# A change to a kernel

A Trainium2 kernel in Tile for eight cores. Each change is traced through the code before it is run; then its result is given, and at the end why.

## The inputs

From the reference program:

~~~python
D_MODEL = 1024
BATCH = 1
SEQ = 256
DEPTH = 1
N_MIXERS = 2
EPS = 1e-5
CONV_WIDTH = 31
CONF_INNER = D_MODEL
SSM_EXPAND = 2
D_INNER = SSM_EXPAND * D_MODEL
SSM_HEAD_DIM = 64
SSM_HEADS = D_INNER // SSM_HEAD_DIM
SSM_GROUPS = 8
SSM_STATE = 128
SSM_CONV = 4
SSD_CHUNK = 128
SSM_CONV_DIM = D_INNER + 2 * SSM_GROUPS * SSM_STATE
SSM_IN_WIDTH = 2 * D_INNER + 2 * SSM_GROUPS * SSM_STATE + SSM_HEADS
N_EXPERTS = 32
TOP_K = 4
D_FF = D_MODEL
SWIGLU_LIMIT = 7.0
SWIGLU_ALPHA = 1.702
MOE_BLOCK = 256
kernel_name = 'hybrid_conformer_mamba2_moe_adaln'
~~~

The reference program's inputs, by name, type and shape, before any split over the cores:

~~~text
x: bfloat16 [1, 256, 1024]
c: bfloat16 [1, 1024]
ada_w: bfloat16 [1, 1024, 6144]
ada_b: bfloat16 [1, 6144]
mix_norm_g: bfloat16 [1, 1024]
ffn_norm_g: bfloat16 [1, 1024]
conf_pw1_w: bfloat16 [1, 1024, 2048]
conf_pw1_b: bfloat16 [1, 2048]
conf_dw_w: bfloat16 [1, 31, 1024]
conf_dw_b: bfloat16 [1, 1024]
conf_ln_g: bfloat16 [1, 1024]
conf_ln_b: bfloat16 [1, 1024]
conf_pw2_w: bfloat16 [1, 1024, 1024]
conf_pw2_b: bfloat16 [1, 1024]
ssm_in_w: bfloat16 [0, 1024, 6176]
ssm_conv_w: bfloat16 [0, 4, 4096]
ssm_conv_b: bfloat16 [0, 4096]
ssm_dt_bias: bfloat16 [0, 32]
ssm_a_log: bfloat16 [0, 32]
ssm_d: bfloat16 [0, 32]
ssm_norm_g: bfloat16 [0, 2048]
ssm_out_w: bfloat16 [0, 2048, 1024]
router_w: bfloat16 [1, 1024, 32]
router_b: bfloat16 [1, 32]
exp_w1: bfloat16 [1, 32, 1024, 2048]
exp_b1: bfloat16 [1, 32, 2048]
exp_w2: bfloat16 [1, 32, 1024, 1024]
exp_b2: bfloat16 [1, 32, 1024]
final_norm_g: bfloat16 [1024]
~~~

## The kernel

This version passes the check below. Parts that the changes do not touch are left out, as marked.

~~~python
from concourse import mybir, bass
from concourse.dve_ops import TENSOR_MUL_SAT, TENSOR_TENSOR_REDUCE
from concourse.masks import make_identity
BF = mybir.dt.bfloat16
F32 = mybir.dt.float32
I32 = mybir.dt.int32
ACTF = mybir.ActivationFunctionType
ALU = mybir.AluOpType
AX = mybir.AxisListType
EPS = 1e-5
GROUPS = [list(range(8))]
def input_shard_spec():
    s8 = ("core_a", "core_b", "hbm")
    return {
        "ada_w": (None, None, s8),
        "ada_b": (None, s8),
        "conf_dw_w": (None, None, s8),
        "conf_dw_b": (None, s8),
        "conf_ln_g": (None, s8),
        "conf_ln_b": (None, s8),
        "conf_pw2_w": (None, s8, None),
        "exp_w1": (None, s8, None, None),
# ... lines 23 to 26 left out
def kernel(tc, ins, outs):
    nc = tc.nc
    sync_dep = mybir.DependencyInfo(mybir.DependencyClass.Sync, mybir.DependencyReason.DATA)
    nosync_dep = mybir.DependencyInfo(mybir.DependencyClass.NoSync, mybir.DependencyReason.DATA)
    stream = []
    def stream_load(dst, src, depth=4):
        d = nc.sync.dma_start(out=dst, in_=src)
        if len(stream) >= depth:
            tc.add_manual_dep(d.ins, stream[-depth].ins.name, sync_dep, reason="bounded stream")
        stream.append(d)
        return d
    def exchange(name, out_ap, in_ap, repeat=None, rearrange=None, **sizes):
        with tc.collective(replica_groups=GROUPS, shared_outs=[out_ap], sems=1, stream=name) as cc:
            (recv,) = cc.sems
            kw = {"repeat": repeat} if repeat else {"rearrange": rearrange}
            if sizes:
                kw["sizes"] = sizes
            inc = cc.remote_dma_broadcast_einops(out_ap, in_ap, remote_sem=recv, **kw)
            cc.wait_inc(recv, inc, acquire=[out_ap])
    ins = {k: v[tuple(slice(None) for _ in v.shape)] for k, v in ins.items()}
    x = ins["x"][0]
    out = outs[0][0]
    w1, w2 = ins["exp_w1"][0], ins["exp_w2"][0]
    from contextlib import ExitStack
    ordered = {mybir.EngineType.PE, mybir.EngineType.DVE, mybir.EngineType.Activation}
    with ExitStack() as es:
        es.enter_context(tc.manual_schedule(engines=ordered))
        const = es.enter_context(tc.sbuf_pool(name="const", bufs=1))
        wpool = es.enter_context(tc.sbuf_pool(name="wpool", bufs=1))
        early = tc.sbuf_pool(name="early", bufs=1)
        ep = early.__enter__()
        psE_cm = tc.psum_pool(name="psE", bufs=1)
        psE = psE_cm.__enter__()
        warm = ep.tile([128, 256], BF, name="warm")
        nc.vector.memset(warm[:], 0.0)
        rows = ep.tile([128, 128], BF, name="rows")
        nc.vector.memset(rows[:], 0.0)
        ones = const.tile([128, 128], BF, name="ones")
        nc.vector.memset(ones[:], 1.0)
        ident = const.tile([128, 128], BF, name="ident")
        make_identity(nc, ident[:])
        wtanh = ep.tile([128, 1], F32, name="wtanh")
        nc.scalar.activation(wtanh[:], warm[:, 0:1], ACTF.Tanh)
        pid_sp = nc.sync.partition_id()
        pid_dve = nc.vector.partition_id()
        c_sb = ep.tile([128, 8], BF, name="c_sb")
        nc.sync.dma_start(out=c_sb[:], in_=ins["c"][0].rearrange("(p k) -> p k", k=8))
        ada_sb = [const.tile([128, 2, 768], BF, name=f"ada{i}", tag=f"t{5 + i}") for i in range(4)]
        adav = ins["ada_w"][0].rearrange("(p k) f -> p k f", k=8)
        x_sb = const.tile([128, 2, 1024], BF, name="x_sb", tag="t3")
        for i in range(4):
# ... lines 78 to 81 left out
        th = ep.tile([128, 8], F32, name="th")
        nc.scalar.activation(th[:], c_sb[:], ACTF.Tanh, scale=0.5)
        adab = ep.tile([1, 768], BF, name="adab")
        d = nc.scalar.dma_start(out=adab[:], in_=ins["ada_b"])
        tc.add_manual_dep(d.ins, stream[-1].ins.name, nosync_dep, reason="the larger loads go first")
        nc.scalar.dma_start(out=rows[0:31, :], in_=ins["conf_dw_w"][0])
        nc.scalar.dma_start(out=rows[31:32, :], in_=ins["conf_dw_b"])
        pid_act = nc.scalar.partition_id()
        nc.scalar.dma_start(out=rows[34:36, :], in_=ins["conf_pw1_b"].rearrange("o (g c) -> (o g) c", g=2)[:, bass.ds(pid_act * 128, 128)])
        nc.gpsimd.dma_start(out=rows[36:44, :], in_=ins["mix_norm_g"].rearrange("o (k p) -> (o k) p", p=128))
        nc.gpsimd.dma_start(out=rows[44:108, :], in_=ins["exp_b1"][0].rearrange("e (j p) -> (e j) p", p=128))
        nc.gpsimd.dma_start(out=rows[32:33, :], in_=ins["conf_ln_g"])
        nc.gpsimd.dma_start(out=rows[33:34, :], in_=ins["conf_ln_b"])
        pw1 = const.tile([128, 8, 2, 128], BF, name="pw1", tag="t4")
        for g in (1, 0):
            src = ins["conf_pw1_w"][0][:, bass.ds(pid_sp * 128 + 1024 * g, 128)].rearrange("(k p) c -> p k c", p=128)
            for k in range(0, 8, 4):
                stream_load(pw1[:, k:k + 4, g, :], src[:, k:k + 4, :])
        pw2 = ep.tile([128, 1024], BF, name="pw2")
        stream_load(pw2[:], ins["conf_pw2_w"][0])
        w1t = [[None] * 4 for _ in range(4)]
        w2t = [[] for _ in range(4)]
        def load_w1(e, c):
            src = w1[e].rearrange("(k p) (g c f) -> p k g c f", p=128, g=2, c=4)
            a = wpool.tile([128, 8, 2, 256], BF, name="wp", bufs=12)
            for k in range(0, 8, 4):
                for g in range(2):
                    stream_load(a[:, k:k + 4, g, :], src[:, k:k + 4, g, c, :])
            w1t[e][c] = a
        def load_w2(e, lo, n):
            src = w2[e].rearrange("(k p) f -> p k f", p=128)
            b = wpool.tile([128, 8, n], BF, name="wp", bufs=12)
            step = 1024 // n
            for k in range(0, 8, step):
                stream_load(b[:, k:k + step, :], src[:, k:k + step, lo:lo + n])
            w2t[e].append((b, lo, n))
# ... lines 118 to 133 left out
        mhalf = const.tile([128, 1], F32, name="mhalf")
        nc.gpsimd.memset(mhalf[:], -0.5)
        FT = const.tile([128, 2, 32], BF, name="FT")
        nc.gpsimd.memset(FT[:], 0.0)
        inv32 = ep.tile([32, 128], BF, name="inv32")
        nc.gpsimd.memset(inv32[:], 1.0 / 32)
        invd = ep.tile([128, 1], BF, name="invd")
        nc.gpsimd.memset(invd[:], 1.0 / 1024)
        onesf = ep.tile([1, 32], F32, name="onesf")
        nc.gpsimd.memset(onesf[:], 1.0)
        upad = ep.tile([128, 286], BF, name="upad")
        nc.gpsimd.memset(upad[:, 0:30], 0.0)
        qrows = ep.tile([4, 3, 256], BF, name="qrows")
        for i, k in enumerate(("conf_pw2_b", "ffn_norm_g")):
            nc.gpsimd.dma_start(out=qrows[:, i, :], in_=ins[k].rearrange("o (q c) -> (o q) c", q=4))
        nc.gpsimd.dma_start(out=qrows[:, 2, :], in_=ins["final_norm_g"].rearrange("(q c) -> q c", q=4))
        rw = ep.tile([128, 8, 32], BF, name="rw")
        nc.gpsimd.dma_start(out=rw[:], in_=ins["router_w"][0].rearrange("(a p) e -> p a e", p=128))
        rb = ep.tile([1, 32], BF, name="rb")
        nc.gpsimd.dma_start(out=rb[:], in_=ins["router_b"])
        b2 = const.tile([4, 1024], BF, name="b2")
        nc.gpsimd.dma_start(out=b2[:], in_=ins["exp_b2"][0])
        tri = ep.tile([128, 128], BF, name="tri")
        nc.gpsimd.affine_select(out=tri[:], in_=ones[:], pattern=[[1, 128]], compare_op=ALU.is_gt, fill=0.0,
                                base=0, channel_multiplier=-1)
        iota = ep.tile([128, 256], F32, name="iota", tag="f2")
        nc.gpsimd.iota(iota[:], pattern=[[1, 256]], base=1, channel_multiplier=0, allow_small_or_imprecise_dtypes=True)
        iotab = ep.tile([128, 256], BF, name="iotab")
        nc.gpsimd.tensor_copy(iotab[:], iota[:])
        def keep_warm(n, tag):
            ps_w = psE.tile([128, 256], F32, name="ps_w", tag=tag)
            for _ in range(n):
                nc.tensor.matmul(ps_w[:], warm[:, 0:128], warm[:], start=True, stop=True)
        keep_warm(18, "b2")
        ca = ep.tile([128, 8], F32, name="ca")
        nc.vector.scalar_tensor_tensor(ca[:], th[:], 1.0, c_sb[:], op0=ALU.add, op1=ALU.mult)
        cab = ep.tile([128, 8, 32], BF, name="cab")
        nc.vector.tensor_scalar(cab[:], ca[:].unsqueeze(2).to_broadcast([128, 8, 32]), 0.5, None, op0=ALU.mult)
        identf = ep.tile([128, 128], F32, name="identf")
        nc.vector.tensor_copy(identf[:], ident[:])
        E4 = ep.tile([4, 128], BF, name="E4")
        nc.vector.tensor_copy(E4[:].rearrange("a (q i) -> a q i", i=32), ident[0:4, 0:4].unsqueeze(2).to_broadcast([4, 4, 32]))
        F16 = ep.tile([128, 16], F32, name="F16")
        nc.vector.tensor_reduce(F16[:], ident[:].rearrange("a (r p) -> a p r", p=16), axis=AX.X, op=ALU.add)
        for t in range(2):
            nc.vector.tensor_copy(FT[:, t, 16 * t:16 * t + 16], F16[:])
        rmask = ep.tile([128, 1], F32, name="rmask")
        nc.vector.tensor_reduce(rmask[:], ident[:, bass.ds(pid_dve * 16, 16)], axis=AX.X, op=ALU.add)
        ST = ep.tile([128, 2, 32], BF, name="ST")
        nc.vector.tensor_scalar(ST[:], FT[:], rmask[:, 0:1], None, op0=ALU.mult)
        I32s = ep.tile([128, 32], F32, name="I32s")
        nc.vector.tensor_reduce(I32s[:], ident[:].rearrange("a (q c) -> a c q", c=32), axis=AX.X, op=ALU.add)
        Ssum = const.tile([128, 128], F32, name="Ssum")
        nc.vector.tensor_scalar(Ssum[:].rearrange("a (q c) -> a q c", c=32), I32s[:].unsqueeze(1).to_broadcast([128, 4, 32]),
                                1.0 / 1024, None, op0=ALU.mult)
        ps_mod = [psE.tile([32, 384], F32, name=f"ps_mod{i}", tag=f"b{i}") for i in range(2)]
        ps_rows = psE.tile([128, 128], BF, name="ps_rows", tag="b4")
        for k in range(8):
            if k == 6:
                nc.tensor.transpose(ps_rows[:], rows[:], ident[:])
                for i in range(2):
                    nc.tensor.matmul(ps_mod[i][:], ones[0:1, 0:32], adab[:, 384 * i:384 * i + 384], start=False, stop=False)
            for i in range(2):
                nc.tensor.matmul(ps_mod[i][:], cab[:, k, :], ada_sb[k // 2][:, k % 2, 384 * i:384 * i + 384],
                                 start=(k == 0), stop=(k == 7))
        ssx = ep.tile([128, 2], F32, name="ssx")
        junk = ep.tile([128, 1024], BF, name="junk")
        junk2 = ep.tile([128, 1024], BF, name="junk2", tag="g")
# ... lines 202 to 204 left out
        rx = ep.tile([128, 2], F32, name="rx")
        nc.vector.tensor_scalar(ssx[:], ssx[:], EPS, None, op0=ALU.add)
        nc.gpsimd.tensor_tensor(rx[:], ssx[:], mhalf[:].to_broadcast([128, 2]), op=ALU.pow)
        xn = const.tile([128, 2, 1024], BF, name="xn", tag="t0")
        nc.vector.tensor_scalar(xn[:, 0, :], x_sb[:, 0, :], rx[:, 0:1], None, op0=ALU.mult)
        nc.vector.tensor_scalar(xn[:, 1, :], x_sb[:, 1, :], rx[:, 1:2], None, op0=ALU.mult)
        cols = const.tile([128, 128], F32, name="cols")
        nc.vector.tensor_copy(cols[:], ps_rows[:])
        for e in range(4):
            up_b = cols[:, 52 + 16 * e:60 + 16 * e]
            nc.gpsimd.tensor_scalar(up_b, up_b, 1.0, None, op0=ALU.add)
        hcol = ep.tile([128, 36], F32, name="hcol")
        nc.vector.tensor_scalar(hcol[:], cols[:, 0:36], 0.5, None, op0=ALU.mult)
        bgh, lgh, lbh = hcol[:, 35:36], hcol[:, 32:33], hcol[:, 33:34]
        diag = const.tile([128, 31, 128], BF, name="diag", tag="big")
        def diag_dve(lo, hi):
            for k in range(lo, hi):
                nc.vector.tensor_scalar(diag[:, k, :], ident[:], hcol[:, k:k + 1], None, op0=ALU.mult)
        def diag_pool(lo, hi):
            for k in range(lo, hi):
                nc.gpsimd.tensor_scalar(diag[:, k, :], ident[:], hcol[:, k:k + 1], None, op0=ALU.mult)
        def diag_act(lo, hi):
            for k in range(lo, hi):
                nc.scalar.activation(diag[:, k, :], ident[:], ACTF.Copy, scale=hcol[:, k:k + 1])
        xnT = const.tile([128, 8, 256], BF, name="xnT", tag="t1")
        pts = [psE.tile([128, 4, 256], BF, name="pt", tag=f"b{2 + kk}") for kk in range(2)]
        for k in range(8):
            for t in range(2):
                nc.tensor.transpose(pts[k // 4][:, k % 4, 128 * t:128 * t + 128], xn[:, t, 128 * k:128 * k + 128], ident[:])
        mod_src = ep.tile([32, 768], BF, name="mod_src")
        nc.vector.tensor_copy(mod_src[:, 0:384], ps_mod[0][:])
        nc.scalar.copy(mod_src[:, 384:768], ps_mod[1][:])
        modb = ep.tile([32, 8, 768], BF, name="modb")
        exchange("x0", modb[:], mod_src[:], repeat="R p f -> S p R f")
        modf = modb[:].rearrange("p r f -> p (r f)")
        nc.vector.tensor_copy(xnT[:, 0:4, :], pts[0][:])
        nc.scalar.copy(xnT[:, 4:8, :], pts[1][:])
        diag_act(23, 25)
        diag_dve(8, 23)
        diag_pool(25, 31)
        ps_q = [psE.tile([128, 512], F32, name=f"ps_q{i}", tag=f"b{5 + i}") for i in range(2)]
        nc.tensor.matmul(ps_q[0][:], E4[:], qrows[:, 0:2, :], start=True, stop=True)
        nc.tensor.matmul(ps_q[1][:, 0:256], E4[:], qrows[:, 2, :], start=True, stop=True)
        qb = ep.tile([128, 2, 256], F32, name="qb")
        fgq = const.tile([128, 256], F32, name="fgq")
        nc.scalar.copy(qb[:], ps_q[0][:])
        nc.scalar.copy(fgq[:], ps_q[1][:, 0:256])
        ps_f = psE.tile([128, 256], F32, name="ps_f", tag="b4")
        for q in range(4):
            for t in range(2):
                nc.tensor.matmul(ps_f[32 * q:32 * q + 32, :], ST[:, t, :], x_sb[:, t, 256 * q:256 * q + 256],
                                 start=(t == 0), stop=False, tile_position=(0, 32 * q), skip_group_check=True)
        keep_warm(12, "b0")
        ps_mix = psE.tile([128, 512], F32, name="ps_mix", tag="b7")
        ps_col = ps_mix[:, 256:280]
        for n in range(16):
            nc.tensor.matmul(ps_col[:, n:n + 1], modf[:, 128 * n:128 * n + 128], inv32[:, 0:1], start=True, stop=True)
        for n in range(8):
            nc.tensor.matmul(ps_col[:, 16 + n:17 + n], modf[:, 3072 + 128 * n:3200 + 128 * n], inv32[:, 0:1], start=True, stop=True)
        scol = ep.tile([128, 8], F32, name="scol")
        nc.vector.scalar_tensor_tensor(scol[:], ps_col[:, 8:16], 1.0, cols[:, 36:44], op0=ALU.add, op1=ALU.mult)
        shcol = ep.tile([128, 16], F32, name="shcol")
        nc.vector.tensor_copy(shcol[:, 0:8], ps_col[:, 0:8])
        hT = const.tile([128, 8, 256], BF, name="hT", tag="t2")
        for k in range(8):
            if k not in (2, 5, 7):
                nc.vector.tensor_scalar(hT[:, k, :], xnT[:, k, :], scol[:, k:k + 1], shcol[:, k:k + 1], op0=ALU.mult, op1=ALU.add)
            else:
                nc.scalar.activation(hT[:, k, :], xnT[:, k, :], ACTF.Identity, scale=scol[:, k:k + 1], bias=shcol[:, k:k + 1])
        keep_warm(4, "b6")
        ps_ag = [psE.tile([128, 256], F32, name=f"ps_ag{i}", tag=f"b{i}") for i in range(2)]
        for k in range(8):
            for g in (1, 0):
                nc.tensor.matmul(ps_ag[g][:], pw1[:, k, g, :], hT[:, k, :], start=(k == 0), stop=(k == 7))
        nc.vector.tensor_copy(shcol[:, 8:16], ps_col[:, 16:24])
        tg = ep.tile([128, 256], F32, name="tg", tag="f0")
        nc.scalar.activation(tg[:], ps_ag[1][:], ACTF.Tanh, scale=0.5, bias=bgh)
        av = ep.tile([128, 256], F32, name="av", tag="f1")
        nc.vector.tensor_scalar(av[:], ps_ag[0][:], cols[:, 34:35], None, op0=ALU.add)
        nc.vector.scalar_tensor_tensor(upad[:, 30:286], tg[:], 1.0, av[:], op0=ALU.add, op1=ALU.mult)
        ps_m = [psE.tile([128, 2, 256], F32, name=f"ps_m{i}", tag=f"b{5 + i}") for i in range(2)]
        for v, base in enumerate((2048, 3072, 4096)):
            for q in range(4):
                nc.tensor.matmul(ps_m[v // 2][32 * q:32 * q + 32, v % 2, :], inv32[:, 0:32],
                                 modf[:, base + 256 * q:base + 256 * q + 256], start=True, stop=True,
                                 tile_position=(0, 32 * q), skip_group_check=True)
        keep_warm(5, "b3")
        mq = ep.tile([128, 3, 256], F32, name="mq")
        nc.scalar.copy(mq[:, 0:2, :], ps_m[0][:])
        nc.scalar.copy(mq[:, 2, :], ps_m[1][:, 0, :])
        g1q, sh2q, sc2q = (mq[:, i, :] for i in range(3))
        ps_cv = psE.tile([128, 256], F32, name="ps_cv", tag="b2")
        for k in range(8, 31):
            nc.tensor.matmul(ps_cv[:], diag[:, k, :], upad[:, k:k + 256], start=(k == 8), stop=(k == 30))
        acc = [ep.tile([128, 256], F32, name=f"acc{i}", tag=t) for i, t in enumerate(("f0", "f1"))]
        nc.vector.tensor_scalar(acc[0][:], upad[:, 0:256], hcol[:, 0:1], cols[:, 31:32], op0=ALU.mult, op1=ALU.add)
        for k in range(1, 8):
            nc.vector.scalar_tensor_tensor(acc[k % 2][:], upad[:, k:k + 256], hcol[:, k:k + 1], acc[(k + 1) % 2][:],
                                           op0=ALU.mult, op1=ALU.add)
        u = ep.tile([128, 256], BF, name="u")
        usq = ep.tile([128, 256], BF, name="usq")
        nc.vector.tensor_tensor(u[:], ps_cv[:], acc[1][:], op=ALU.add)
        nc.vector.tensor_tensor(usq[:], u[:], u[:], op=ALU.mult)
        g2r = ep.tile([4, 1024], F32, name="g2r")
        g2c = const.tile([128, 8], F32, name="g2c")
        ps_g2c = ps_mix[:, 352:360]
        for n in range(8):
            nc.tensor.matmul(ps_g2c[:, n:n + 1], modf[:, 5120 + 128 * n:5248 + 128 * n], inv32[:, 0:1], start=True, stop=True)
        pw2g = ep.tile([128, 1024], BF, name="pw2g", tag="g")
        def gate_rows(h):
            ps_g1 = psE.tile([128, 512], F32, name="ps_g1", tag="b5")
            nc.tensor.matmul(ps_g1[:], inv32[:], modf[:, 2048 + 512 * h:2560 + 512 * h], start=True, stop=True)
            ps_g2 = psE.tile([4, 512], F32, name="ps_g2", tag="b6")
            nc.tensor.matmul(ps_g2[:], inv32[:, 0:4], modf[:, 5120 + 512 * h:5632 + 512 * h], start=True, stop=True)
            return ps_g1, ps_g2
        def gate_rows_out(h, ps_g1, ps_g2):
            nc.vector.scalar_tensor_tensor(pw2g[:, 512 * h:512 * h + 512], ps_g1[:], 0.5, pw2[:, 512 * h:512 * h + 512],
                                           op0=ALU.mult, op1=ALU.mult)
            nc.scalar.copy(g2r[:, 512 * h:512 * h + 512], ps_g2[:])
        gr = gate_rows(0)
        ps_st = psE.tile([128, 4], F32, name="ps_st", tag="b3")
# ... lines 326 to 328 left out
        st_src = ep.tile([128, 4], F32, name="st_src")
        nc.vector.tensor_copy(st_src[:], ps_st[:])
        st_all = ep.tile([128, 8, 4], F32, name="st_all")
        exchange("x1", st_all[:], st_src[:], repeat="R p f -> S p R f")
        ps_uT = psE.tile([128, 2, 128], BF, name="ps_uT", tag="b1")
        for t in range(2):
            nc.tensor.transpose(ps_uT[:, t, :], u[:, 128 * t:128 * t + 128], ident[:])
        rwf = ep.tile([128, 8, 32], F32, name="rwf")
        nc.vector.tensor_copy(rwf[:], rw[:])
        rbf = ep.tile([1, 32], F32, name="rbf")
        nc.vector.tensor_copy(rbf[:], rb[:])
        sh2b = ep.tile([128, 8, 32], F32, name="sh2b")
        nc.vector.tensor_copy(sh2b[:], shcol[:, 8:16].unsqueeze(2).to_broadcast([128, 8, 32]))
        a2q = ep.tile([128, 256], F32, name="a2q")
        nc.vector.scalar_tensor_tensor(a2q[:], sc2q, 1.0, qb[:, 1, :], op0=ALU.add, op1=ALU.mult)
        xb = ep.tile([128, 256], F32, name="xb", tag="f3")
        nc.vector.tensor_tensor(xb[:], g1q, qb[:, 0, :], op=ALU.mult)
        gate_rows_out(0, *gr)
        gr = gate_rows(1)
        gate_rows_out(1, *gr)
        nc.scalar.copy(g2c[:], ps_g2c)
        ps_C = ps_mix[0:32, 288:320]
        nc.tensor.matmul(ps_C, onesf[:], rbf[:], start=True, stop=False)
        for k in range(8):
            nc.tensor.matmul(ps_C, sh2b[:, k, :], rwf[:, k, :], start=False, stop=(k == 7))
        Crow = ep.tile([32, 32], F32, name="Crow")
        nc.scalar.copy(Crow[:], ps_C)
        xbh = ep.tile([128, 2, 256], BF, name="xbh", tag="f0")
        nc.scalar.copy(xbh[:, 0, :], xb[:])
        keep_warm(8, "b3")
        mv = ep.tile([128, 4], F32, name="mv")
        nc.vector.tensor_reduce(mv[:], st_all[:].rearrange("p r v -> p v r"), axis=AX.X, op=ALU.add)
        nvar = ep.tile([128, 2], F32, name="nvar")
        nc.vector.scalar_tensor_tensor(nvar[:], mv[:, 0:2], -1.0, mv[:, 0:2], op0=ALU.mult, op1=ALU.mult)
        var = ep.tile([128, 2], F32, name="var")
        nc.vector.scalar_tensor_tensor(var[:], nvar[:], EPS, mv[:, 2:4], op0=ALU.add, op1=ALU.add)
        rstd = ep.tile([128, 2], F32, name="rstd")
        nc.vector.tensor_scalar(var[:], var[:], EPS, None, op0=ALU.max)
        nc.gpsimd.tensor_tensor(rstd[:], var[:], mhalf[:].to_broadcast([128, 2]), op=ALU.pow)
        un = ep.tile([128, 2, 128], BF, name="un")
        ps_un = [psE.tile([128, 256], BF, name=f"ps_un{i}", tag=f"b{2 - 2 * i}") for i in range(2)]
        for t in range(2):
            nc.vector.tensor_scalar(un[:, t, :], ps_uT[:, t, :], mv[:, t:t + 1], rstd[:, t:t + 1], op0=ALU.subtract, op1=ALU.mult)
            for i in range(2):
                nc.tensor.transpose(ps_un[i][:, 128 * t:128 * t + 128], un[:, t, :], ident[:])
        keep_warm(5, "b3")
        tz = ep.tile([128, 256], F32, name="tz", tag="f1")
        nc.scalar.activation(tz[:], ps_un[0][:], ACTF.Tanh, scale=lgh, bias=lbh)
        z = ep.tile([128, 256], F32, name="z", tag="f4")
        nc.vector.tensor_scalar(z[:], ps_un[1][:], cols[:, 32:33], cols[:, 33:34], op0=ALU.mult, op1=ALU.add)
        vT = ep.tile([128, 256], BF, name="vT")
        nc.vector.scalar_tensor_tensor(vT[:], tz[:], 1.0, z[:], op0=ALU.add, op1=ALU.mult)
        nc.vector.tensor_tensor(xbh[:, 1, :], xb[:], xbh[:, 0, :], op=ALU.subtract)
        yp = const.tile([128, 2, 1024], BF, name="yp", tag="t0")
        for t in range(2):
            for h in range(2):
                ps_y = psE.tile([128, 512], F32, name="ps_y", tag=f"b{2 * t + h}")
# ... lines 386 to 388 left out
                else:
                    nc.scalar.copy(yp[:, t, 512 * h:512 * h + 512], ps_y[:])
        yr = const.tile([128, 2, 1024], BF, name="yr", tag="big")
        exchange("x2", yr[:], yp[:], rearrange="R (S p) t f -> S (R p) t f", S=8, p=16)
        for v in range(2):
            nc.tensor.matmul(ps_f[:], ident[:], xbh[:, v, :], start=False, stop=False, skip_group_check=True)
        act = [const.tile([128, 8, 256], BF, name="act0", tag="t2")]
        b2g = const.tile([4, 1024], BF, name="b2g")
        nc.vector.tensor_tensor(b2g[:], b2[:], g2r[:], op=ALU.mult)
        keep_warm(28, "b0")
        for q in range(4):
            for t in range(2):
                nc.tensor.matmul(ps_f[32 * q:32 * q + 32, :], FT[:, t, :], yr[:, t, 256 * q:256 * q + 256],
                                 start=False, stop=(t == 1), tile_position=(0, 32 * q), skip_group_check=True)
        xa = ep.tile([128, 256], F32, name="xa", tag="f1")
        nc.vector.tensor_tensor(xa[:], ps_f[:], a2q[:], op=ALU.mult)
        ss1 = ep.tile([128, 1], F32, name="ss1")
        nc.scalar.activation(junk[:, 0:256], ps_f[:], ACTF.Square, accum_out=ss1[:])
        ps_s = psE.tile([128, 1], F32, name="ps_s", tag="b5")
        ps_t = psE.tile([128, 2, 128], F32, name="ps_t", tag="b6")
# ... lines 409 to 411 left out
        xaT = ep.tile([128, 2, 128], F32, name="xaT", tag="f2")
        nc.vector.tensor_copy(xaT[:], ps_t[:])
        ms1 = ep.tile([128, 1], F32, name="ms1")
        nc.vector.tensor_scalar(ms1[:], ps_s[:], EPS, None, op0=ALU.add)
        r1 = ep.tile([128, 1], F32, name="r1")
        nc.gpsimd.tensor_tensor(r1[:], ms1[:], mhalf[:], op=ALU.pow)
        ps_l = ps_mix[0:32, 320:352]
        for q in range(4):
            for h in range(2):
                nc.tensor.matmul(ps_l, xaT[:, h, 32 * q:32 * q + 32], rwf[:, 2 * q + h, :], start=(q == 0 and h == 0),
                                 stop=(q == 3 and h == 1))
        keep_warm(16, "b0")
        lg = ep.tile([32, 32], F32, name="lg")
        nc.vector.scalar_tensor_tensor(lg[:], ps_l, r1[0:32, 0:1], Crow[:], op0=ALU.mult, op1=ALU.add)
        m8 = ep.tile([32, 8], F32, name="m8")
        nc.vector.max(m8[:], lg[:])
        nm = ep.tile([32, 1], F32, name="nm")
        nc.vector.tensor_scalar(nm[:], m8[:, 0:1], -1.0, None, op0=ALU.mult)
        ex = ep.tile([32, 32], F32, name="ex")
        nc.scalar.activation(ex[:], lg[:], ACTF.Exp, bias=nm[:])
        h2b = ep.tile([128, 256], BF, name="h2b")
        nc.vector.scalar_tensor_tensor(h2b[:], xa[:], r1[:, 0:1], sh2q, op0=ALU.mult, op1=ALU.add)
        gt = ep.tile([32, 32], F32, name="gt")
        gsum = ep.tile([32, 1], F32, name="gsum")
        nc.vector.scalar_tensor_tensor(gt[:], lg[:], m8[:, 3:4], ex[:], op0=ALU.is_ge, op1=ALU.mult, accum_out=gsum[:])
        nc.vector.reciprocal(gsum[:], gsum[:])
        gn = ep.tile([32, 32], F32, name="gn")
        nc.vector.tensor_scalar(gn[:], gt[:], gsum[:, 0:1], None, op0=ALU.mult)
        g4 = ep.tile([128, 2, 4], F32, name="g4")
        h2 = const.tile([128, 2, 1024], BF, name="h2", tag="t1")
        h2s = ep.tile([32, 1024], BF, name="h2s")
        for q in range(4):
            if q % 2 == 0:
                nc.vector.tensor_copy(h2s[:, 256 * q:256 * q + 256], h2b[32 * q:32 * q + 32, :])
            else:
                nc.scalar.copy(h2s[:, 256 * q:256 * q + 256], h2b[32 * q:32 * q + 32, :])
        exchange("x4", g4[:], gn[:], rearrange="R (t p) (S e) -> S (R p) t e", t=2, p=16, S=8, e=4)
        exchange("x3", h2[:], h2s[:], repeat="R (t p) f -> S (R p) t f", t=2, p=16)
        x1h = const.tile([128, 256], BF, name="x1h")
        nc.scalar.copy(x1h[:], ps_f[:])
        x1l = const.tile([128, 256], BF, name="x1l")
        nc.vector.tensor_tensor(x1l[:], ps_f[:], x1h[:], op=ALU.subtract)
        mk = ep.tile([128, 2, 4], BF, name="mk")
        nc.vector.tensor_scalar(mk[:], g4[:], 0.0, None, op0=ALU.is_gt)
        ps_c = psE.tile([1, 4], F32, name="ps_c", tag="b6")
        nc.tensor.matmul(ps_c[:], ones[:, 0:1], mk[:, 0, :], start=True, stop=False)
        nc.tensor.matmul(ps_c[:], ones[:, 0:1], mk[:, 1, :], start=False, stop=True)
        ps_k = psE.tile([128, 2, 4], F32, name="ps_k", tag="b5")
        nc.tensor.matmul(ps_k[:, 0, :], tri[:], mk[:, 0, :], start=True, stop=True)
        nc.tensor.matmul(ps_k[:, 1, :], ones[:], mk[:, 0, :], start=True, stop=False)
        nc.tensor.matmul(ps_k[:, 1, :], tri[:], mk[:, 1, :], start=False, stop=True)
        cnt = const.tile([1, 4], I32, name="cnt")
        nc.vector.tensor_scalar(cnt[:], ps_c[:], 16.0, None, op0=ALU.max)
        rk = ep.tile([128, 2, 4], F32, name="rk")
        nc.vector.scalar_tensor_tensor(rk[:], ps_k[:], 1.0, mk[:], op0=ALU.add, op1=ALU.mult)
        P = const.tile([128, 4, 2, 256], BF, name="P", tag="t4")
        PG = const.tile([128, 4, 2, 256], BF, name="PG", tag="t3")
        def select(e):
            for t in range(2):
                nc.vector.tensor_scalar(P[:, e, t, :], iotab[:], rk[:, t, e:e + 1], None, op0=ALU.is_equal)
        select(0)
        big = ep.tile([1, 4], F32, name="big")
        nc.vector.tensor_scalar(big[:], ps_c[:], 128.5, None, op0=ALU.is_gt)
        ext = const.tile([1, 9], I32, name="ext")
        nc.vector.tensor_scalar(ext[:, 0:4], big[:], 511.0, 1.0, op0=ALU.mult, op1=ALU.add)
        nc.vector.tensor_scalar(ext[:, 4:5], big[:, 3:4], 255.0, 1.0, op0=ALU.mult, op1=ALU.add)
        nc.vector.tensor_scalar(ext[:, 5:9], big[:], 127.0, 1.0, op0=ALU.mult, op1=ALU.add)
        gh = ep.tile([128, 2, 4], F32, name="gh")
        nc.vector.tensor_scalar(gh[:], g4[:], 0.5, None, op0=ALU.mult)
        for e in range(4):
            for t in range(2):
                nc.gpsimd.tensor_scalar(PG[:, e, t, :], iotab[:], rk[:, t, e:e + 1], gh[:, t, e:e + 1],
                                        op0=ALU.is_equal, op1=ALU.mult)
        why = "a count over 256 tokens is at most 256 and is clamped from below"
        free = {}
        def load(eng, src, top):
            return nc.values_load_multi_w_load_instructions(src, engines=[eng.engine], min_val=1, max_val=top,
                                                            skip_runtime_bounds_check_because=why)[1]
        def shape(eng, pattern):
            n = free.get(eng.engine, 0)
            free[eng.engine] = n + 1
            r = eng.shape_register(n)
            return r, eng.move_shape([r], [pattern])
# ... lines 495 to 502 left out
        def after(inst, rm):
            tc.add_manual_dep(inst.ins, rm[1].ins.name, nosync_dep, reason="shape register")
            return inst
        def S(ap, rm):
            return ap.shape_from_register(rm[0])
        g4T = const.tile([4, 256], BF, name="g4T")
        xg = [const.tile([128, 8, 256], BF, name=f"xg{e}", tag=f"t{5 + e}") for e in range(4)]
        act.append(const.tile([128, 8, 256], BF, name="act1", tag="t0"))
        swi = const.tile([128, 6, 2, 256], BF, name="swi", tag="big")
# ... lines 512 to 514 left out
        po = [[psM.tile([128, 512], F32, name=f"po{t}{h}") for h in range(2)] for t in range(2)]
        def gather(e, k2):
            ps_g = psM.tile([128, 2, 256], F32, name="py" if e < 2 else "pg", bufs=2)
            for j in range(2):
                k = 2 * k2 + j
                for t in range(2):
                    after(nc.tensor.matmul(S(ps_g[:, j, :], pe_n[e]), h2[:, t, 128 * k:128 * k + 128],
                                           S(P[:, e, t, :], pe_n[e]), start=(t == 0), stop=(t == 1)), pe_n[e])
            if k2 % 2 == 0:
                after(nc.vector.tensor_copy(S(xg[e][:, 2 * k2:2 * k2 + 2, :], dv_2[e]), S(ps_g[:], dv_2[e])), dv_2[e])
            else:
                after(nc.scalar.activation(S(xg[e][:, 2 * k2:2 * k2 + 2, :], ac_2[e]), S(ps_g[:], ac_2[e]), ACTF.Copy), ac_2[e])
        def scatter_matrices(e):
            ps_p = psM.tile([128, 2, 256], BF, name="py", bufs=2)
            for m in range(2):
                for t in range(2):
                    nc.tensor.transpose(ps_p[:, m, 128 * t:128 * t + 128], PG[:, e, t, 128 * m:128 * m + 128], ident[:])
            nc.scalar.copy(pgt[:, e, :, :], ps_p[:])
        pending = []
        def finish_act():
            while pending:
                pending.pop(0)()
        def w1_piece(e, c):
            i = c % 2
            for gu in range(2):
                pg = psM.tile([128, 2, 256], F32, name="pg", bufs=2)
# ... lines 541 to 554 left out
            def rest():
                lim = 3.0e38
                after(nc.vector.tensor_scalar(S(up[i], dv_2[e]), S(up[i], dv_2[e]), 8.0, -6.0,
                                              op0=ALU.min, op1=ALU.max), dv_2[e])
                after(nc.vector.tensor_scalar(S(tm[i], dv_2[e]), S(tm[i], dv_2[e]), 1.0, None, op0=ALU.add), dv_2[e])
                for jj in range(2):
                    after(nc.vector.custom_op(TENSOR_MUL_SAT, out=S(gm[i][:, jj, :], dv_n[e]), in0=S(gm[i][:, jj, :], dv_n[e]),
                                              in1=S(up[i][:, jj, :], dv_n[e]), s0=lim, s1=-lim), dv_n[e])
                for jj in range(2):
                    after(nc.vector.custom_op(TENSOR_MUL_SAT, out=S(act[e % 2][:, 2 * c + jj, :], dv_n[e]),
                                              in0=S(gm[i][:, jj, :], dv_n[e]), in1=S(tm[i][:, jj, :], dv_n[e]),
                                              s0=lim, s1=-lim), dv_n[e])
            pending.append(rest)
        ny = [0, 0]
        def w2_piece(e, i):
# ... lines 570 to 574 left out
            for d2 in range(n // 256):
                py = psM.tile([128, 2, 256], F32, name="py", bufs=2)
# ... lines 577 to 591 left out
            def turn():
                s0, s1 = y0[ny[1] % 2], y1[ny[1] % 2]
                ny[1] += 1
                pt = psM.tile([128, 2, 512], BF, name="py", bufs=2)
# ... lines 596 to 606 left out
                def combine():
                    for t in range(2):
                        dst = po[t][h]
                        nc.tensor.matmul(dst[:, o:o + n], pgt[:, e, 0, 128 * t:128 * t + 128], s0[:, 0:n], start=False,
                                         stop=False, skip_group_check=True)
                        after(nc.tensor.matmul(S(dst[:, o:o + n], pe_m[rm]), pgt[:, e, 1, 128 * t:128 * t + 128], S(s1[:, 0:n], pe_m[rm]),
                                               start=False, stop=(e == 3), skip_group_check=True), pe_m[rm])
# ... lines 614 to 626 left out
        ps_gt = psM.tile([4, 256], F32, name="py", bufs=2)
# ... lines 628 to 635 left out
        y1 = [late.tile([128, 512], BF, name=f"y1{i}") for i in range(2)]
        y0 = [late.tile([128, 512], BF, name=f"y0{i}") for i in range(2)]
        yT = [late.tile([128, 2, 256], BF, name=f"yT{i}") for i in range(4)]
        for b in yT + y1:
            nc.gpsimd.memset(b[:], 0.0)
        pgt = late.tile([128, 4, 2, 256], BF, name="pgt")
# ... lines 642 to 673 left out
        def send(i):
            _, lo, n = w2t[3][i]
            h, o = lo // 512, lo % 512
            ob = late.tile([128, 2, n], BF, name=f"osb{i}")
            nc.vector.tensor_copy(ob[:, 0, :], po[0][h][:, o:o + n])
            nc.scalar.copy(ob[:, 1, :], po[1][h][:, o:o + n])
            rv = late.tile([128, 2, n], BF, name=f"orv{i}")
            exchange(f"x5{i}", rv[:], ob[:], rearrange="R (S p) t f -> S (R p) t f", S=8, p=16)
            orv.append(rv)
# ... lines 683 to 695 left out
        ps_o = psM.tile([128, 256], F32, name="pg", bufs=2)
        nc.tensor.matmul(ps_o[:], ident[:], x1h[:], start=True, stop=False, skip_group_check=True)
        nc.tensor.matmul(ps_o[:], ident[:], x1l[:], start=False, stop=False, skip_group_check=True)
        ss2 = late.tile([128, 1], F32, name="ss2")
        xf = late.tile([128, 256], F32, name="xf")
        jk = late.tile([128, 256], BF, name="jk")
# ... lines 702 to 711 left out
        ps_s2 = psM.tile([128, 1], F32, name="py", bufs=2)
        nc.tensor.matmul(ps_s2[:], Ssum[:], ss2[:], start=True, stop=True)
        ms2 = late.tile([128, 1], F32, name="ms2")
        nc.vector.tensor_scalar(ms2[:], ps_s2[:], EPS, None, op0=ALU.add)
        r2 = late.tile([128, 1], F32, name="r2")
        nc.gpsimd.tensor_tensor(r2[:], ms2[:], mhalf[:], op=ALU.pow)
        fin = late.tile([32, 1024], BF, name="fin")
# ... lines 719 to 724 left out
        fall = late.tile([128, 2, 1024], BF, name="fall")
# ... lines 726 to 728 left out
~~~

## The check

Each version is built for the chip and then run in the instruction-level simulator with its race detector on. The run must end, and the outputs must be finite and agree with the reference within bounds. A version can fail by a data race, a semaphore race, a deadlock, NaN or inf, wrong values, a read of memory that it has not written, or a refusal by the build. The simulator fills memory that was never written with NaN and refuses most reads of bytes that still belong to an earlier tile. Tile gives a tile its slot at its first write; tiles of one tag take their slots in the order in which the code first writes them, while other ready work may be reordered; a deadlock over slots is found when the kernel is built.

## Change 1, to the kernel above

~~~diff
--- before.py
+++ after.py
@@ -82,16 +82,15 @@
         th = ep.tile([128, 8], F32, name="th")
         nc.scalar.activation(th[:], c_sb[:], ACTF.Tanh, scale=0.5)
         adab = ep.tile([1, 768], BF, name="adab")
-        d = nc.scalar.dma_start(out=adab[:], in_=ins["ada_b"])
-        tc.add_manual_dep(d.ins, stream[-1].ins.name, nosync_dep, reason="the larger loads go first")
         nc.scalar.dma_start(out=rows[0:31, :], in_=ins["conf_dw_w"][0])
-        nc.scalar.dma_start(out=rows[31:32, :], in_=ins["conf_dw_b"])
-        pid_act = nc.scalar.partition_id()
-        nc.scalar.dma_start(out=rows[34:36, :], in_=ins["conf_pw1_b"].rearrange("o (g c) -> (o g) c", g=2)[:, bass.ds(pid_act * 128, 128)])
+        nc.gpsimd.dma_start(out=adab[:], in_=ins["ada_b"])
         nc.gpsimd.dma_start(out=rows[36:44, :], in_=ins["mix_norm_g"].rearrange("o (k p) -> (o k) p", p=128))
         nc.gpsimd.dma_start(out=rows[44:108, :], in_=ins["exp_b1"][0].rearrange("e (j p) -> (e j) p", p=128))
         nc.gpsimd.dma_start(out=rows[32:33, :], in_=ins["conf_ln_g"])
         nc.gpsimd.dma_start(out=rows[33:34, :], in_=ins["conf_ln_b"])
+        nc.gpsimd.dma_start(out=rows[31:32, :], in_=ins["conf_dw_b"])
+        pb = ep.tile([2, 128], BF, name="pb")
+        nc.sync.dma_start(out=pb[:], in_=ins["conf_pw1_b"].rearrange("o (g c) -> (o g) c", g=2)[:, bass.ds(pid_sp * 128, 128)])
         pw1 = const.tile([128, 8, 2, 128], BF, name="pw1", tag="t4")
         for g in (1, 0):
             src = ins["conf_pw1_w"][0][:, bass.ds(pid_sp * 128 + 1024 * g, 128)].rearrange("(k p) c -> p k c", p=128)
@@ -146,13 +145,9 @@
         qrows = ep.tile([4, 3, 256], BF, name="qrows")
         for i, k in enumerate(("conf_pw2_b", "ffn_norm_g")):
             nc.gpsimd.dma_start(out=qrows[:, i, :], in_=ins[k].rearrange("o (q c) -> (o q) c", q=4))
-        nc.gpsimd.dma_start(out=qrows[:, 2, :], in_=ins["final_norm_g"].rearrange("(q c) -> q c", q=4))
         rw = ep.tile([128, 8, 32], BF, name="rw")
-        nc.gpsimd.dma_start(out=rw[:], in_=ins["router_w"][0].rearrange("(a p) e -> p a e", p=128))
         rb = ep.tile([1, 32], BF, name="rb")
-        nc.gpsimd.dma_start(out=rb[:], in_=ins["router_b"])
         b2 = const.tile([4, 1024], BF, name="b2")
-        nc.gpsimd.dma_start(out=b2[:], in_=ins["exp_b2"][0])
         tri = ep.tile([128, 128], BF, name="tri")
         nc.gpsimd.affine_select(out=tri[:], in_=ones[:], pattern=[[1, 128]], compare_op=ALU.is_gt, fill=0.0,
                                 base=0, channel_multiplier=-1)
@@ -190,7 +185,6 @@
         ps_rows = psE.tile([128, 128], BF, name="ps_rows", tag="b4")
         for k in range(8):
             if k == 6:
-                nc.tensor.transpose(ps_rows[:], rows[:], ident[:])
                 for i in range(2):
                     nc.tensor.matmul(ps_mod[i][:], ones[0:1, 0:32], adab[:, 384 * i:384 * i + 384], start=False, stop=False)
             for i in range(2):
@@ -208,14 +202,6 @@
         xn = const.tile([128, 2, 1024], BF, name="xn", tag="t0")
         nc.vector.tensor_scalar(xn[:, 0, :], x_sb[:, 0, :], rx[:, 0:1], None, op0=ALU.mult)
         nc.vector.tensor_scalar(xn[:, 1, :], x_sb[:, 1, :], rx[:, 1:2], None, op0=ALU.mult)
-        cols = const.tile([128, 128], F32, name="cols")
-        nc.vector.tensor_copy(cols[:], ps_rows[:])
-        for e in range(4):
-            up_b = cols[:, 52 + 16 * e:60 + 16 * e]
-            nc.gpsimd.tensor_scalar(up_b, up_b, 1.0, None, op0=ALU.add)
-        hcol = ep.tile([128, 36], F32, name="hcol")
-        nc.vector.tensor_scalar(hcol[:], cols[:, 0:36], 0.5, None, op0=ALU.mult)
-        bgh, lgh, lbh = hcol[:, 35:36], hcol[:, 32:33], hcol[:, 33:34]
         diag = const.tile([128, 31, 128], BF, name="diag", tag="big")
         def diag_dve(lo, hi):
             for k in range(lo, hi):
@@ -231,6 +217,12 @@
         for k in range(8):
             for t in range(2):
                 nc.tensor.transpose(pts[k // 4][:, k % 4, 128 * t:128 * t + 128], xn[:, t, 128 * k:128 * k + 128], ident[:])
+        nc.tensor.transpose(ps_rows[:], rows[:], ident[:])
+        ps_mix = psE.tile([128, 512], F32, name="ps_mix", tag="b7")
+        ps_pb = ps_mix[:, 360:362]
+        pbc = ep.tile([128, 2], F32, name="pbc")
+        pbh = ep.tile([128, 2], F32, name="pbh")
+        bgh = pbh[:, 1:2]
         mod_src = ep.tile([32, 768], BF, name="mod_src")
         nc.vector.tensor_copy(mod_src[:, 0:384], ps_mod[0][:])
         nc.scalar.copy(mod_src[:, 384:768], ps_mod[1][:])
@@ -239,30 +231,47 @@
         modf = modb[:].rearrange("p r f -> p (r f)")
         nc.vector.tensor_copy(xnT[:, 0:4, :], pts[0][:])
         nc.scalar.copy(xnT[:, 4:8, :], pts[1][:])
+        cols = const.tile([128, 128], F32, name="cols")
+        nc.vector.tensor_copy(cols[:], ps_rows[:])
+        for e in range(4):
+            up_b = cols[:, 52 + 16 * e:60 + 16 * e]
+            nc.gpsimd.tensor_scalar(up_b, up_b, 1.0, None, op0=ALU.add)
+        hcol = ep.tile([128, 36], F32, name="hcol")
+        nc.vector.tensor_scalar(hcol[:], cols[:, 0:36], 0.5, None, op0=ALU.mult)
+        lgh, lbh = hcol[:, 32:33], hcol[:, 33:34]
         diag_act(23, 25)
-        diag_dve(8, 23)
+        diag_dve(8, 20)
+        nc.vector.tensor_scalar(pbc[:], ps_pb, 1.0, None, op0=ALU.mult)
+        nc.vector.tensor_scalar(pbh[:], ps_pb, 0.5, None, op0=ALU.mult)
+        diag_dve(20, 23)
         diag_pool(25, 31)
-        ps_q = [psE.tile([128, 512], F32, name=f"ps_q{i}", tag=f"b{5 + i}") for i in range(2)]
-        nc.tensor.matmul(ps_q[0][:], E4[:], qrows[:, 0:2, :], start=True, stop=True)
-        nc.tensor.matmul(ps_q[1][:, 0:256], E4[:], qrows[:, 2, :], start=True, stop=True)
+        nc.tensor.matmul(ps_pb, pb[:], ident[0:2, 0:2], start=True, stop=True)
+        ps_q0 = psE.tile([128, 512], F32, name="ps_q0", tag="b5")
+        nc.tensor.matmul(ps_q0[:], E4[:], qrows[:, 0:2, :], start=True, stop=True)
         qb = ep.tile([128, 2, 256], F32, name="qb")
         fgq = const.tile([128, 256], F32, name="fgq")
-        nc.scalar.copy(qb[:], ps_q[0][:])
-        nc.scalar.copy(fgq[:], ps_q[1][:, 0:256])
+        nc.scalar.copy(qb[:], ps_q0[:])
         ps_f = psE.tile([128, 256], F32, name="ps_f", tag="b4")
         for q in range(4):
             for t in range(2):
                 nc.tensor.matmul(ps_f[32 * q:32 * q + 32, :], ST[:, t, :], x_sb[:, t, 256 * q:256 * q + 256],
                                  start=(t == 0), stop=False, tile_position=(0, 32 * q), skip_group_check=True)
         keep_warm(12, "b0")
-        ps_mix = psE.tile([128, 512], F32, name="ps_mix", tag="b7")
         ps_col = ps_mix[:, 256:280]
         for n in range(16):
             nc.tensor.matmul(ps_col[:, n:n + 1], modf[:, 128 * n:128 * n + 128], inv32[:, 0:1], start=True, stop=True)
         for n in range(8):
             nc.tensor.matmul(ps_col[:, 16 + n:17 + n], modf[:, 3072 + 128 * n:3200 + 128 * n], inv32[:, 0:1], start=True, stop=True)
         scol = ep.tile([128, 8], F32, name="scol")
-        nc.vector.scalar_tensor_tensor(scol[:], ps_col[:, 8:16], 1.0, cols[:, 36:44], op0=ALU.add, op1=ALU.mult)
+        scol_op = nc.vector.scalar_tensor_tensor(scol[:], ps_col[:, 8:16], 1.0, cols[:, 36:44], op0=ALU.add, op1=ALU.mult)
+        late_d = nc.gpsimd.dma_start(out=qrows[:, 2, :], in_=ins["final_norm_g"].rearrange("(q c) -> q c", q=4))
+        tc.add_manual_dep(late_d.ins, scol_op.ins.name, sync_dep, reason="the exchange goes first")
+        late_d = nc.gpsimd.dma_start(out=rw[:], in_=ins["router_w"][0].rearrange("(a p) e -> p a e", p=128))
+        tc.add_manual_dep(late_d.ins, scol_op.ins.name, sync_dep, reason="the exchange goes first")
+        late_d = nc.gpsimd.dma_start(out=rb[:], in_=ins["router_b"])
+        tc.add_manual_dep(late_d.ins, scol_op.ins.name, sync_dep, reason="the exchange goes first")
+        late_d = nc.gpsimd.dma_start(out=b2[:], in_=ins["exp_b2"][0])
+        tc.add_manual_dep(late_d.ins, scol_op.ins.name, sync_dep, reason="the exchange goes first")
         shcol = ep.tile([128, 16], F32, name="shcol")
         nc.vector.tensor_copy(shcol[:, 0:8], ps_col[:, 0:8])
         hT = const.tile([128, 8, 256], BF, name="hT", tag="t2")
@@ -280,7 +289,7 @@
         tg = ep.tile([128, 256], F32, name="tg", tag="f0")
         nc.scalar.activation(tg[:], ps_ag[1][:], ACTF.Tanh, scale=0.5, bias=bgh)
         av = ep.tile([128, 256], F32, name="av", tag="f1")
-        nc.vector.tensor_scalar(av[:], ps_ag[0][:], cols[:, 34:35], None, op0=ALU.add)
+        nc.vector.tensor_scalar(av[:], ps_ag[0][:], pbc[:, 0:1], None, op0=ALU.add)
         nc.vector.scalar_tensor_tensor(upad[:, 30:286], tg[:], 1.0, av[:], op0=ALU.add, op1=ALU.mult)
         ps_m = [psE.tile([128, 2, 256], F32, name=f"ps_m{i}", tag=f"b{5 + i}") for i in range(2)]
         for v, base in enumerate((2048, 3072, 4096)):
@@ -333,28 +342,10 @@
         ps_uT = psE.tile([128, 2, 128], BF, name="ps_uT", tag="b1")
         for t in range(2):
             nc.tensor.transpose(ps_uT[:, t, :], u[:, 128 * t:128 * t + 128], ident[:])
-        rwf = ep.tile([128, 8, 32], F32, name="rwf")
-        nc.vector.tensor_copy(rwf[:], rw[:])
-        rbf = ep.tile([1, 32], F32, name="rbf")
-        nc.vector.tensor_copy(rbf[:], rb[:])
-        sh2b = ep.tile([128, 8, 32], F32, name="sh2b")
-        nc.vector.tensor_copy(sh2b[:], shcol[:, 8:16].unsqueeze(2).to_broadcast([128, 8, 32]))
-        a2q = ep.tile([128, 256], F32, name="a2q")
-        nc.vector.scalar_tensor_tensor(a2q[:], sc2q, 1.0, qb[:, 1, :], op0=ALU.add, op1=ALU.mult)
-        xb = ep.tile([128, 256], F32, name="xb", tag="f3")
-        nc.vector.tensor_tensor(xb[:], g1q, qb[:, 0, :], op=ALU.mult)
         gate_rows_out(0, *gr)
         gr = gate_rows(1)
         gate_rows_out(1, *gr)
         nc.scalar.copy(g2c[:], ps_g2c)
-        ps_C = ps_mix[0:32, 288:320]
-        nc.tensor.matmul(ps_C, onesf[:], rbf[:], start=True, stop=False)
-        for k in range(8):
-            nc.tensor.matmul(ps_C, sh2b[:, k, :], rwf[:, k, :], start=False, stop=(k == 7))
-        Crow = ep.tile([32, 32], F32, name="Crow")
-        nc.scalar.copy(Crow[:], ps_C)
-        xbh = ep.tile([128, 2, 256], BF, name="xbh", tag="f0")
-        nc.scalar.copy(xbh[:, 0, :], xb[:])
         keep_warm(8, "b3")
         mv = ep.tile([128, 4], F32, name="mv")
         nc.vector.tensor_reduce(mv[:], st_all[:].rearrange("p r v -> p v r"), axis=AX.X, op=ALU.add)
@@ -378,7 +369,6 @@
         nc.vector.tensor_scalar(z[:], ps_un[1][:], cols[:, 32:33], cols[:, 33:34], op0=ALU.mult, op1=ALU.add)
         vT = ep.tile([128, 256], BF, name="vT")
         nc.vector.scalar_tensor_tensor(vT[:], tz[:], 1.0, z[:], op0=ALU.add, op1=ALU.mult)
-        nc.vector.tensor_tensor(xbh[:, 1, :], xb[:], xbh[:, 0, :], op=ALU.subtract)
         yp = const.tile([128, 2, 1024], BF, name="yp", tag="t0")
         for t in range(2):
             for h in range(2):
@@ -390,12 +380,33 @@
                     nc.scalar.copy(yp[:, t, 512 * h:512 * h + 512], ps_y[:])
         yr = const.tile([128, 2, 1024], BF, name="yr", tag="big")
         exchange("x2", yr[:], yp[:], rearrange="R (S p) t f -> S (R p) t f", S=8, p=16)
+        a2q = ep.tile([128, 256], F32, name="a2q")
+        nc.vector.scalar_tensor_tensor(a2q[:], sc2q, 1.0, qb[:, 1, :], op0=ALU.add, op1=ALU.mult)
+        xb = ep.tile([128, 256], F32, name="xb", tag="f3")
+        nc.vector.tensor_tensor(xb[:], g1q, qb[:, 0, :], op=ALU.mult)
+        xbh = ep.tile([128, 2, 256], BF, name="xbh", tag="f0")
+        nc.scalar.copy(xbh[:, 0, :], xb[:])
+        nc.vector.tensor_tensor(xbh[:, 1, :], xb[:], xbh[:, 0, :], op=ALU.subtract)
+        rwf = ep.tile([128, 8, 32], F32, name="rwf")
+        nc.vector.tensor_copy(rwf[:], rw[:])
+        rbf = ep.tile([1, 32], F32, name="rbf")
+        nc.vector.tensor_copy(rbf[:], rb[:])
+        sh2b = ep.tile([128, 8, 32], F32, name="sh2b")
+        nc.vector.tensor_copy(sh2b[:], shcol[:, 8:16].unsqueeze(2).to_broadcast([128, 8, 32]))
         for v in range(2):
             nc.tensor.matmul(ps_f[:], ident[:], xbh[:, v, :], start=False, stop=False, skip_group_check=True)
         act = [const.tile([128, 8, 256], BF, name="act0", tag="t2")]
         b2g = const.tile([4, 1024], BF, name="b2g")
-        nc.vector.tensor_tensor(b2g[:], b2[:], g2r[:], op=ALU.mult)
-        keep_warm(28, "b0")
+        ps_C = ps_mix[0:32, 288:320]
+        nc.tensor.matmul(ps_C, onesf[:], rbf[:], start=True, stop=False)
+        for k in range(8):
+            nc.tensor.matmul(ps_C, sh2b[:, k, :], rwf[:, k, :], start=False, stop=(k == 7))
+        Crow = ep.tile([32, 32], F32, name="Crow")
+        nc.scalar.copy(Crow[:], ps_C)
+        ps_q1 = psE.tile([128, 256], F32, name="ps_q1", tag="b5")
+        nc.tensor.matmul(ps_q1[:], E4[:], qrows[:, 2, :], start=True, stop=True)
+        nc.scalar.copy(fgq[:], ps_q1[:])
+        keep_warm(18, "b0")
         for q in range(4):
             for t in range(2):
                 nc.tensor.matmul(ps_f[32 * q:32 * q + 32, :], FT[:, t, :], yr[:, t, 256 * q:256 * q + 256],
@@ -451,6 +462,7 @@
         nc.scalar.copy(x1h[:], ps_f[:])
         x1l = const.tile([128, 256], BF, name="x1l")
         nc.vector.tensor_tensor(x1l[:], ps_f[:], x1h[:], op=ALU.subtract)
+        nc.vector.tensor_tensor(b2g[:], b2[:], g2r[:], op=ALU.mult)
         mk = ep.tile([128, 2, 4], BF, name="mk")
         nc.vector.tensor_scalar(mk[:], g4[:], 0.0, None, op0=ALU.is_gt)
         ps_c = psE.tile([1, 4], F32, name="ps_c", tag="b6")
~~~

### Trace

1. Hunks in order.
 - a: `adab` and the `conf_dw_b` row move to the gpsimd queue. `pid_act` and the load of `rows[34:36]` go. A new `pb` [2,128] BF is loaded on sync using `pid_sp`.
 - b: the loads of `qrows[:, 2, :]`, `rw`, `rb` and `b2` leave the early part.
 - c: the transpose of `rows` leaves the `k == 6` branch.
 - d: `cols` and `hcol` leave their place.
 - e: the `rows` transpose follows the `xn` transposes. `ps_mix` (tag b7), the view `ps_pb = ps_mix[:, 360:362]`, `pbc`, `pbh` and `bgh` are declared.
 - f: `cols`/`hcol` return; `diag_dve` splits at 20, with two vector reads of `ps_pb` between; a matmul into `ps_pb` follows; `ps_q` becomes `ps_q0` on b5; the four late loads depend on `scol_op`.
 - g: `av` takes `pbc[:, 0:1]`.
 - h, i, j: `rwf`, `rbf`, `sh2b`, `a2q`, `xb`, `xbh`, `ps_C` and `Crow` move after exchange x2. `ps_q1` on b5 feeds `fgq`. `keep_warm` drops from 28 to 18.
 - k: the `b2g` product moves after `x1l`.

2. Hunk a. Does anything still need rows 34 and 35? `nc.vector.memset(rows[:], 0.0)` leaves zeros there, so `cols[:, 34:36]` is finite. The printed readers of column 34 (`av`) and of hcol 35 (`bgh`) both switch to the new tiles. `pid_sp` exists before `pb` is loaded. The removed manual dependency only ordered `adab` behind the larger loads; Tile's own dependency still orders the `adab` DMA before its matmuls.

3. Hunks c, d and e. `ps_rows` keeps b4, and its first write is now after the `pts` transposes. `ps_f`, next on b4, is written after `cols` reads `ps_rows`: on PE, the `rows` transpose comes first, then `ps_pb`, `ps_q0`, `ps_f`; on DVE, `tensor_copy(cols[:], ps_rows[:])` precedes the diag work and needs nothing from `ps_f`. The names `cols` and `hcol` are bound before the first call of `diag_act(23, 25)`, so the closures find them. Printed reads of `hcol` elsewhere come later.

4. New operands of the `ps_pb` matmul. Stationary `pb` is [2,128], moving `ident[0:2, 0:2]` is [2,2], both BF from partition 0; the output is [128,2] F32 at columns 360 and 361, bytes 1440 to 1447 of the 2048-byte bank. Other users of `ps_mix` are 256:280, 288:320, 320:352 and 352:360. They do not overlap. The product gives column g holding row g of `pb`, which is the intended bias layout.

5. Who writes `ps_pb` before its first read? The text order in hunk f is:
 `diag_dve(8, 20)`
 `nc.vector.tensor_scalar(pbc[:], ps_pb, 1.0, None, op0=ALU.mult)`
 `nc.vector.tensor_scalar(pbh[:], ps_pb, 0.5, None, op0=ALU.mult)`
 `diag_dve(20, 23)`
 `diag_pool(25, 31)`
 `nc.tensor.matmul(ps_pb, pb[:], ident[0:2, 0:2], start=True, stop=True)`.
 The two reads are traced before the only write. `diag_dve` runs k=8 to 19 (12 instructions), then the reads, then k=20, 21, 22; none of those writes `ps_mix`. Hunk e only declares the tile and takes a view.

6. Could tracing turn that into a read after the write? Dependencies come from the access history as instructions are traced. At the `pbc` read the history of `ps_mix` holds no write, so no read-after-write edge exists. When the matmul is traced, the reads are earlier accesses, so the edge is write-after-read: PE waits for DVE. DVE is in `ordered`, so its program order stands as well. The matmul therefore cannot supply the reads on any schedule.

7. Could an earlier write of the same bytes help? `ps_mix` is a fresh tile whose `ps_col` writes come still later. In the printed lines b7 has no earlier tile, so its bytes were never written; an unseen earlier tile on b7 would make them another tile's bytes. Either way `ps_pb` is not valid content. A tile also gets its slot at its first write, and here a read precedes that write, so the read may even name a tile without a slot. Whether the builder itself refuses that is not shown.

8. Consequence if it ran: `pbc` and `pbh` would carry NaN into `av` and into `bgh` in `tg`, then `upad`. The faulty read comes before any of those.

9. Remaining places: accumulation in b7. The Trainium skill's PSUM page says a `first_mm` matmul clears the bits of the whole bank on the quadrants it writes. In b7 the `ps_C` chain opens with `start=True` and runs through k=7 with no other b7 start between; the `ps_q1` matmul is in b5. `ps_l` starts afterwards. The `ps_pb` start precedes every chain there.

10. Tags b5 and f0. `ps_q1` follows `ps_g1` of `gate_rows(1)`, whose reader is the pw2g product already earlier on DVE; `ps_s` comes after the `fgq` copy. `xbh` on f0 follows `acc[0]`, whose last read is the k=7 accumulation, since that writes `acc[1]`. `xb` on f3 has no printed rival.

11. Late loads. Does the wait on `scol_op` close a cycle? `scol` needs `ps_col` (exchange x0) and `cols`; neither needs `rw`, `rb`, `b2` or `qrows[:, 2, :]`. Their readers `rwf`, `rbf`, `ps_q1` and `b2g` come after in order. `ps_q0` reads only `qrows[:, 0:2, :]`, loaded early. On ACT the order `xbh`, `Crow`, `fgq` matches PE's `xbh` matmuls, `ps_C`, `ps_q1`. No cycle appears.

12. Hunk k. `b2g` is now written after `x1l`; `g2r` is complete from `gate_rows_out`. Its reader lies in left-out lines after `x1l`; nothing printed reads it sooner.

13. Weighing. The one fault found is the read of `ps_pb` in steps 5 to 7, certain on every schedule because trace order places it before the sole write. It should be met first as a read of memory that no instruction has written. A build-time stop over a tile read before it has a slot is the lesser alternative; NaN downstream would be only a later symptom. The forecast is a failure by unwritten read.

Verdict before the run: it reads memory that it has not written, or goes out of bounds (chance of passing: 3 in 100).

### Result

The version read memory that it had not written, or went out of bounds.

~~~text
concourse.bass_interp.WorkerFailure: Worker process crashed during simulation: 1 (exit code 1), 2 (exit code 1), 3 (exit code 1), 4 (exit code 1), 5 (exit code 1), 6 (exit code 1), 7 (exit code 1), 8 (exit code 1)
Worker 1 raised RuntimeError: Attempt to read data for psum tensor ps_mix_394 (id: 7) accessed memory that's uninitialized
(The other workers' errors are in this exception's `raised`, and on stderr.)
~~~

## Trying a fix

Steps 5 to 7 found this fault: `ps_mix_394` (id: 7), named by worker 1, is the tile `ps_mix` of tag `b7`, read for `pbc` before its first matmul. The repair must trace that `ps_pb` matmul ahead of both reads.

~~~diff
--- before.py
+++ after.py
@@ -241,4 +241,5 @@
         lgh, lbh = hcol[:, 32:33], hcol[:, 33:34]
         diag_act(23, 25)
+        nc.tensor.matmul(ps_pb, pb[:], ident[0:2, 0:2], start=True, stop=True)
         diag_dve(8, 20)
         nc.vector.tensor_scalar(pbc[:], ps_pb, 1.0, None, op0=ALU.mult)
@@ -246,5 +247,4 @@
         diag_dve(20, 23)
         diag_pool(25, 31)
-        nc.tensor.matmul(ps_pb, pb[:], ident[0:2, 0:2], start=True, stop=True)
         ps_q0 = psE.tile([128, 512], F32, name="ps_q0", tag="b5")
         nc.tensor.matmul(ps_q0[:], E4[:], qrows[:, 0:2, :], start=True, stop=True)
~~~

The matmul gives both `ps_pb` reads a write to wait for. No PE instruction stands between its old and new place, so the PE order stays the same. DVE now waits for PE and the `pb` load, neither of which needs `pbc`, `pbh` or the later diagonals, so no cycle closes. No tile or space is added. What remains is a second fault hidden behind the first, in the late loads or the moved router work; steps 9 to 12 found none in the printed lines. Chance of passing: 90 in 100.

The patched version passed the check.

The pass confirms that the build and the simulator accept both `ps_pb` reads once the matmul is traced above them; the patched version was not run on a chip. The patch cures the fault and gives up no part of the change. Because DVE keeps its program order, `diag_dve(20, 23)` now stands behind reads that wait for PE and the `pb` load. The printed lines show no other place to mend.

## Why change 1 failed

Tile derives dependencies from accesses in traced order, so a read gets a read-after-write edge only from writes traced before it; a later write waits for the read instead. Before the change both biases came through `rows`: `cols` was copied from `ps_rows` after the transpose in the text, and `bgh` and `av` took their columns from `hcol` and `cols`.

A chip would be harmed too (not run): the Trainium skill's PSUM page says data there persists from whatever the previous kernel left, so the gate and value biases would be stale numbers, or zeros in the first kernel of a fresh process.

The trace in hindsight. The forecast was right. Steps 5 and 6 decided it and hold. The result settles the doubt left in step 7: the build accepted a tile read before its first write, and the simulator stopped the run. Step 12 relied on left-out lines for the reader of `b2g`. The pass of the patched version is consistent with steps 9 to 11, which found no second fault.

To carry over. When a change moves a result to another tile, or moves its writer or its readers, check that the producing instruction stands above the first reader in the traced text, since Tile will not supply a read with a write that comes later.
